# A change to a kernel

A Trainium2 kernel in raw Bass. Each change is traced through the code before it is run; then its result is given, and at the end why.

## The inputs

From the reference program:

~~~python
D_MODEL = 1024
BATCH = 1
SEQ = 512
DEPTH = 2
GRID_W = 64
CTX_LEN = 256
D_MIX = D_MODEL
GROUP_W = D_MIX // 4
HEAD_DIM = 64
NA_HEADS = GROUP_W // HEAD_DIM
NA_WIN_ROWS = 8
NA_WIN_COLS = 16
CONV_CH = GROUP_W
CONV_K = 31
GQA_Q_HEADS = GROUP_W // HEAD_DIM
GQA_KV_HEADS = GQA_Q_HEADS // 2
DIFF_HEADS = 4
DIFF_QK_DIM = GROUP_W // (2 * DIFF_HEADS)
DIFF_V_DIM = 2 * DIFF_QK_DIM
N_EXPERTS = 16
D_EXPERT = D_MODEL
EC_CAPACITY_FACTOR = 2
Q_BLOCK = 128
ROPE_BASE = 10000.0
EPS = 1e-6
IN_SPLITS = (
    NA_HEADS * HEAD_DIM, NA_HEADS * HEAD_DIM, NA_HEADS * HEAD_DIM,
    2 * CONV_CH,
    GQA_Q_HEADS * HEAD_DIM, GQA_KV_HEADS * HEAD_DIM, GQA_KV_HEADS * HEAD_DIM,
    2 * DIFF_HEADS * DIFF_QK_DIM, 2 * DIFF_HEADS * DIFF_QK_DIM, DIFF_HEADS * DIFF_V_DIM,
)
D_IN = sum(IN_SPLITS)
IN_OFFSETS = tuple(int(v) for v in np.cumsum(IN_SPLITS)[:-1])
kernel_name = "hybrid_parallel_group_diffusion_block"
~~~

The reference program's inputs, by name, type and shape:

~~~text
x: float32 [1, 512, 1024]
c: float32 [1, 1024]
ctx: float32 [1, 256, 1024]
c_ctx: float32 [1024]
norm1_g: float32 [2, 1024]
w_mod: float32 [2, 1024, 6144]
b_mod: float32 [2, 6144]
w_in: float32 [2, 1024, 2560]
na_rpb: float32 [2, 4, 15, 31]
conv_dw_w: float32 [2, 31, 256]
conv_dw_b: float32 [2, 256]
conv_ln_g: float32 [2, 256]
conv_ln_b: float32 [2, 256]
conv_pw_w: float32 [2, 256, 256]
conv_pw_b: float32 [2, 256]
gqa_qn_g: float32 [2, 64]
gqa_kn_g: float32 [2, 64]
diff_lq1: float32 [2, 32]
diff_lk1: float32 [2, 32]
diff_lq2: float32 [2, 32]
diff_lk2: float32 [2, 32]
diff_norm_g: float32 [2, 64]
w_out: float32 [2, 1024, 1024]
norm2_g: float32 [2, 1024]
w_router: float32 [2, 1024, 16]
w_gate: float32 [2, 16, 1024, 1024]
w_up: float32 [2, 16, 1024, 1024]
w_down: float32 [2, 16, 1024, 1024]
final_g: float32 [1024]
~~~

## The kernel

This version passes the check below. Parts that the changes do not touch are left out, as marked.

~~~python
from contextlib import ExitStack
import math
import numpy as np
import concourse.bass as bass
from concourse import mybir
F32 = mybir.dt.float32
I32 = mybir.dt.int32
U32 = mybir.dt.uint32
ALU = mybir.AluOpType
ACT = mybir.ActivationFunctionType
AX = mybir.AxisListType
P = 128
D = 1024
KD = D // P
LAT, CTX = 512, 256
TOK = LAT + CTX
TL, TC = LAT // P, CTX // P
# ... lines 18 to 32 left out
PAIRS = E // 2
# ... lines 34 to 49 left out
for _name, _n in (("ident", P), ("ones_d", P), ("ones_c", P), ("ones_h", P), ("swap32", P), ("swap16", P),
                  ("mask", MASK_N), ("eps", 1), ("pick", 4)):
# ... lines 52 to 67 left out
N_EX, N_PT = 8, 2
PT_AT = WORK_AT
EX_AT = PT_AT + N_PT * 2 * TOK
# ... lines 71 to 92 left out
def program(nc, a, out):
    ctx = ExitStack()
    with ctx:
        def sb(name, shape):
            return ctx.enter_context(nc.sbuf_tensor(name, shape, F32))
# ... lines 98 to 112 left out
        rsum = sb("rsum", [P, 16])
        rows_l = ctx.enter_context(nc.sbuf_tensor("rows_l", [P, PAIRS], I32))
        rows_c = ctx.enter_context(nc.sbuf_tensor("rows_c", [64, PAIRS], I32))
        add_l = ctx.enter_context(nc.sbuf_tensor("add_l", [64, E], I32))
# ... lines 117 to 122 stand in the diff
        def view(at, *shape, parts=P):
            n = int(np.prod(shape))
            v = arena[0:parts, at:at + n]
            if len(shape) == 2:
# ... lines 127 to 130 left out
        def sm(l, name):
            lo, hi = SMALL[name]
            return small[:, l, lo:hi]
        def cst(name, parts=P):
# ... lines 135 to 140 stand in the diff
        val = view(V_AT, 6, 640)
        acc, th, z = view(ACC_AT, 2, ACCW), view(TH_AT, 2, TOK), view(Z_AT, 2, ZW)
        a_raw = arena[:, ACC_AT:ACC_AT + 2 * TOK].rearrange("p (a b) -> p a b", b=TOK)
        tab = view(TAB_AT, 4, LAT)
# ... lines 145 to 148 left out
        ex = view(EX_AT, N_EX, TOK)
# ... lines 150 to 156 left out
        rk = view(RK_AT, 4, P, parts=TK)
        wrk, top = view(WRK_AT, LAT, parts=TK), view(VAL_AT, 64, parts=TK)
# ... lines 159 to 162 left out
        s_ctx, yc = view(XC_AT, CTX), view(EX_AT + 3 * TOK, D)
        y_two = u[:, :, :].rearrange("p k t -> p (k t)")[:, 4 * D:6 * D].rearrange("p (e d) -> p e d", d=D)
        yrl, yrc = y_two[0:64, :, :], y_two[64:96, :, :]
        y_back = u[:, :, :].rearrange("p k t -> p (k t)").rearrange("p (t d) -> p t d", d=D)
# ... lines 167 to 171 left out
        rank_t = view(SLOT_AT + 64, 64, parts=E).bitcast(U32)
        HE_L = (HE_AT, NINTH_AT + KD * BLK)
        he_of = [[view(HE_L[l] + i * KD * 64, KD, 64) for i in range(3 - l)] for l in range(LAYERS)]
        h_tok_of = [[view(at_ + i * 512, 512) for i in range(3 - l)] for l, at_ in enumerate((HTOK_AT, YL_AT))]
        xe_of = [[view(XE_AT + i * KD * 192, KD, 192) for i in range(2)], [view(HE_L[1] + 2 * KD * 64, KD, P)] * 2]
        assert HE_L[1] + 2 * KD * 64 + KD * P <= YL_AT
# ... lines 178 to 189 stand in the diff
                SINCE[n] = n_
                sig[n, 0] = sig[n, 1] = ctx.enter_context(nc.semaphore(n))
        def since(n, l):
            return l * SINCE[n]
        per_layer = "tap e_clear u_st e_s e_g e_xmm e_xev e_gu e_tanh e_h e_dn e_y e_sc e_acc self".split()
        for n in ("e_ht", "e_hev", "e_cgu"):
            sig[n] = ctx.enter_context(nc.semaphore(n))
        at_sem = {n: ctx.enter_context(nc.semaphore("at_" + n))
                  for n in "s_mm s_max s_exp s_rec p_norm t_mm t_act t_dve o_mm o_ev self s_half".split()}
# ... lines 199 to 201 left out
        def parts_of(l, second=False):
            both = [(0, LAT, 0), (LAT, CTX, 1)]
            return both[:1] if (l and second) else both
# ... lines 205 to 208 left out
        STREAM += [("bias", 0)] + [("mod", m) for m in range(8, 13)]
        STREAM += [("out", 0, 0), ("out", 0, 1)] + [("mod", m) for m in range(13, 2 * MOD_BLOCKS)]
        STREAMS = [STREAM, [("in", 1, b) for b in range(IN_BLOCKS)] + [("bias", 1)] + [("out", 1, b) for b in range(OUT_BLOCKS)]]
# ... lines 212 to 238 left out
        def values(i):
            return [("v", i, t) for t in range(TL + TC)]
# ... lines 241 to 245 left out
        P_STEPS += [("blk", 3), ("t", 10), ("c_mean",)] + values(1)[:3] + [("c_sq",)] + values(1)[3:5] + [("c_var",)]
# ... lines 247 to 285 left out
        for l in range(LAYERS):
            at_l = Attention()
            at_l.base = dict(totals)
            tiles = [("lat", t) for t in range(TL)] + [("ctx", t) for t in range(TC if l == 0 else 0)]
# ... lines 290 to 336 left out
        def _(sp):
# ... lines 338 to 349 left out
            for l in range(LAYERS):
                for key in STREAMS[l]:
# ... lines 352 to 355 left out
                    elif key[0] == "bias":
# ... lines 357 to 361 left out
                for j in range(12 * PAIRS):
# ... lines 363 to 369 left out
                    elif j < 9 and s == 6:
                        sp.wait_ge(sig["u_st", l], 16 * (TL + (TC if l == 0 else 0)))
                    elif j < 9 and s == 7:
                        sp.wait_ge(sig["ut_ev", l], since("ut_ev", l) + 2 * (TL + (TC if l == 0 else 0)))
                    fill(at["exp", l] + j, a["w_exp"][l, j // 12, j % 12])
            for k in range(KD):
                sp.wait_ge(sig["fin_out"], k + 1)
# ... lines 377 to 379 left out
        def _(pe):
# ... lines 381 to 409 left out
            def mod_pick(m, bank, tok, c0=256):
                pe.wait_ge(sig["mod_cp"], m + 1)
                for x in range(2):
                    mm = pe.matmul(ps[:, bank, c0 + 4 * x:c0 + 4 + 4 * x], tok[:, P * x:P * x + P], cst("pick"),
                                   start=True, stop=True)
                mm.then_inc(sig["mod_pk"], 1)
            def modulation(ms):
                for m in ms:
                    mod_products(m, mod_bank(m))
                    if m > ms[0]:
# ... lines 420 to 444 stand in the diff
                for step in P_STEPS:
                    what = step[0]
                    if what == "blk":
# ... lines 448 to 451 left out
                        if blk == 0:
                            pe.wait_ge(sig["n1_root", l], since("n1_root", l) + 1)
                    elif what == "t":
                        kind, _, ct, _ = T_TILES[step[1]]
                        if nt >= 2:
                            pe.wait_ge(sig["t_ev", l], since("t_ev", l) + nt - 1)
                        b = 2 * (nt % 2)
                        halves = [(0, LAT, b)] + ([(LAT, CTX, b + 1)] if t_width(l, kind) > LAT else [])
# ... lines 460 to 464 left out
                        nt += 1
                        pay()
                        now = (at["in", l, blk], sig["t_mm", l], since("t_mm", l) + nt)
                    elif what == "v":
                        _, c0, cn, _ = V_COLS[step[1]]
                        t = step[2]
                        if nv == 2 * (TL + TC):
# ... lines 472 to 474 left out
                        for k in range(KD):
                            if nv == 0:
                                pe.wait_ge(sig["n1_u", l], since("n1_u", l) + k + 1)
                            elif nv == TL:
# ... lines 479 to 489 left out
                    elif what == "c_mean":
                        pe.wait_ge(sig["tap", l], 2 * TAPS)
                        for j in range(2):
                            for t0, n, c in pc:
                                s0 = t0 + (2 * HALO if c else 0)
                                mm = pe.matmul(ps[:, 6 + c, 0:n], cst("ones_c"), acc[:, j, s0:s0 + n],
                                               start=j == 0, stop=j == 1)
                        mm.then_inc(sig["c_mean", l], 1)
                    elif what == "c_var":
                        pe.wait_ge(sig["c_sq", l], since("c_sq", l) + 2)
                        for j in range(2):
                            for t0, n, c in pc:
                                mm = pe.matmul(ps[:, 6 + c, 0:n], cst("ones_c"), tmp[j][:, t0:t0 + n],
                                               start=j == 0, stop=j == 1)
                        mm.then_inc(sig["c_var", l], 1)
                    elif what == "c_pw":
                        co = step[1]
                        if co == 0:
                            pe.wait_ge(sig["c_act", l], since("c_act", l) + 1)
# ... lines 509 to 557 left out
                for _, what, i in sorted(steps):
# ... lines 559 to 580 left out
                    elif what == "turn":
# ... lines 582 to 592 left out
                        for x, y in enumerate(blocks_):
                            p, e = at_l.heads[h0 + y // n]
                            mm = pe.transpose(ps[:, 3 + i % 4, P * x:P * x + P],
                                              ex[:, (2 * p + e) % N_EX, P * (y % n):P * (y % n) + P], cst("ident"))
# ... lines 597 to 620 left out
                wp = parts_of(0)[:2 - l]
                if l == 0:
                    pe.wait_ge(sig["mod_ev"], MOD_N[0])
                for i in range(2):
                    pe.wait_ge(sig["dn_sq", l], since("dn_sq", l) + i + 1)
                    for t0, n, c in wp:
                        mm = pe.matmul(ps[:, 2 * i + c, 0:n], cst("ones_h"), ex[:, i, t0:t0 + n], start=True, stop=True)
                    mm.then_inc(sig["dn_mm", l], 1)
                pe.wait_ge(sig["c_y", l], since("c_y", l) + 1)
                def out_products(i, ks):
                    for k in ks:
                        for t0, n, c in wp:
# ... lines 633 to 635 left out
                for i in range(KD):
# ... lines 637 to 645 left out
                    mm = out_products(i, range(6 if i < 2 else 0, KD))
                    mm.then_inc(sig["o_mm", l], 1)
                    pay()
                    if ct == 3:
# ... lines 650 to 662 stand in the diff
                        mod_products(m, 4 + m % 2)
                    pay()
                    for m in MOD_N:
                        mod_pick(m, 4 + m % 2, MOD_TOK["out"][m % 2])
                nt = TL + (TC if l == 0 else 0)
                wr = small[:, l, SMALL["router"][0]:SMALL["b_mod"][1]]
                for gs in ((0, 1), (2,))[:nt // 2 - 1]:
# ... lines 670 to 677 left out
                for x in range(2):
                    mm = pe.transpose(ps[:, 3, P * x:P * x + 16 * nt], rt[0:16 * nt, P * x:P * x + P],
                                      cst("ident", 16 * nt)[:, 0:16 * nt])
                mm.then_inc(sig["r_mm", l], 1)
# ... lines 682 to 684 left out
                for x in range(2 * nt):
                    if x == UT_FIRST:
                        pe.wait_ge(sig["r_aff", l], since("r_aff", l) + 1)
                        for t in range(nt):
                            mm = pe.transpose(ps[0:E, t // 4, P * (t % 4):P * (t % 4) + P], lg[:, t, :], cst("ident"))
                        mm.then_inc(sig["r_tr", l], 1)
                    if x >= 2:
                        pe.wait_ge(sig["ut_ev", l], since("ut_ev", l) + x - 1)
                    for y in range(4):
                        mm = pe.transpose(ps[:, 4 + x % 2, P * y:P * y + P],
                                          u[:, 4 * (x % 2) + y, P * (x // 2):P * (x // 2) + P], cst("ident"))
# ... lines 696 to 707 left out
                for x in range(4 if both else 2):
                    mm = pe.transpose(ps[:, 3, tk * x:tk * x + tk], rk[0:tk, x, :], cst("ident", tk)[:, 0:tk])
                mm.then_inc(sig["r_ptr", l], 1)
                pe.wait_ge(sig["ut_ev", l], since("ut_ev", l) + 2 * nt)
# ... lines 712 to 720 left out
                def gather(buf, cnt, groups=range(4)):
                    pe.wait_ge(sig["e_g", l], (cnt + 1) * (32 if both else 16))
                    for g0 in groups[::2]:
                        pe.wait_ge(sig["e_xev", l], cnt * 4 + g0)
                        for y in range(4):
                            d0, bank, c0 = P * (2 * g0 + y), 6 + y // 2, XW * (y % 2)
                            mm = pe.transpose(ps[:, bank, c0:c0 + P], xt[:, d0:d0 + P], cst("ident"))
# ... lines 728 to 756 left out
                def y_fill(n):
                    if n == 0:
                        pe.wait_ge(sig["y_back"], 16 * (TL + TC))
# ... lines 760 to 849 left out
                if both:
                    pe.wait_ge(sig["e_s", l], 1)
                    pe.wait_ge(sig["e_y", l], DN * PAIRS + DN // 2)
                    for dt in range(KD):
                        if dt == KD // 2:
                            pe.wait_ge(sig["e_y", l], DN * (PAIRS + 1))
                        pe.wait_ge(sig["e_acc", l], FILLS - 1 + dt)
# ... lines 857 to 866 stand in the diff
            act.activation(cond_t[:], cond[:], ACT.Tanh, scale=0.5).then_inc(sig["cond_tanh"], 1)
            def mod_copy(m, bank, tok):
                act.wait_ge(sig["mod_mm"], m + 1)
# ... lines 870 to 875 stand in the diff
                        if k >= 3:
                            act.wait_ge(sig["n2_add", l], since("n2_add", l) + k - 2)
                        act.activation(ex[:, k % 2 if k else 3, 0:t1], h[:, k, 0:t1], ACT.Square).then_inc(sig["n2_sq", l], 1)
                        continue
                    if k >= 2:
                        act.wait_ge(sig["n1_mm", l], since("n1_mm", l) + k - 1)
                    if l:
                        act.wait_ge(sig["e_acc", l - 1], FILLS + k + 1)
                    act.activation(ex[:, k % 2, 0:t1], h[:, k, 0:t1], ACT.Square).then_inc(sig["n1_sq", l], 1)
                if which == "n2":
# ... lines 886 to 892 stand in the diff
                if which == "n2" and l == 0:
                    for m in MOD_N:
                        mod_copy(m, 4 + m % 2, MOD_TOK["out"][m % 2])
                sh = 0 if which == "n1" else 24
                for t0, n, c in parts:
                    for k in range(KD):
                        act.wait_ge(sig[which + "_pre", l], since(which + "_pre", l) + KD * c + k + 1)
                        act.activation(u[:, k, t0:t0 + n], u[:, k, t0:t0 + n], ACT.Identity,
                                       bias=mod[:, l, sh + k, c:c + 1]).then_inc(sig[which + "_u", l], 1)
            for l in range(LAYERS):
# ... lines 903 to 906 left out
                norm("n1", l, parts_of(l))
                act.wait_ge(sig["n1_u", l], since("n1_u", l) + 2 * KD)
                nt = nv = 0
                pc = parts_of(0)[:2 - l]
                wc = pc[-1][0] + pc[-1][1]
                for step in P_STEPS:
                    what = step[0]
                    if what == "t":
                        kind, _, _, dst = T_TILES[step[1]]
                        wd = t_width(l, kind)
                        src = bank2(2 * (nt % 2), wd)
                        act.wait_ge(sig["t_mm", l], since("t_mm", l) + nt + 1)
# ... lines 919 to 922 left out
                        else:
                            scale = {"nq": HD ** -0.5, "dq": DQ ** -0.5}.get(kind, 1.0)
                            last = act.activation(qk[:, dst, 0:wd], src, ACT.Copy, scale=scale)
                        last.then_inc(sig["t_ev", l], 1)
                        nt += 1
# ... lines 928 to 933 left out
                    elif what == "c_sq":
                        act.wait_ge(sig["c_cent", l], since("c_cent", l) + 1)
# ... lines 936 to 940 left out
                    elif what == "c_var":
                        act.wait_ge(sig["c_var", l], since("c_var", l) + 1)
                        act.activation(tmp[2][:, 0:wc], bank2(6, wc), ACT.Sqrt,
                                       bias=cst("eps")).then_inc(sig["c_root", l], 1)
# ... lines 945 to 951 left out
                    elif what == "c_pw":
                        co = step[1]
                        act.wait_ge(sig["c_pw", l], since("c_pw", l) + co + 1)
                        act.activation(conv_y[:, co, 0:wc], bank2(6, wc), ACT.Identity, scale=0.5,
                                       bias=sm(l, "pw_b")[:, co:co + 1]).then_inc(sig["c_out", l], 1)
# ... lines 957 to 960 left out
                    elif what == "hn":
# ... lines 962 to 964 left out
                        act.activation(hn_tmp[i][:, 0:wd], bank2(HN_BANK[i], wd), ACT.Sqrt,
                                       bias=cst("eps")).then_inc(sig["hn_root", l], 1)
# ... lines 967 to 978 left out
                for _, what, i in sorted(steps):
# ... lines 980 to 983 left out
                    elif what == "exp":
                        kn = keys(at_l.pairs[i // 2])
                        act.wait_ge(s["s_max"], s0["units"] + i + 1)
                        act.activation(ex[:, i % N_EX, 0:kn], ex[:, i % N_EX, 0:kn], ACT.Exp, scale=-1.0,
                                       bias=negmax[:, i % 16:i % 16 + 1],
# ... lines 989 to 1004 left out
                for i in range(2):
                    act.activation(ex[:, i, 0:wc], u[:, 6 + i, 0:wc], ACT.Square).then_inc(sig["dn_sq", l], 1)
                for i in range(2):
                    act.wait_ge(sig["dn_mm", l], since("dn_mm", l) + i + 1)
                    act.activation(ex[:, i, 0:wc], bank2(2 * i, wc), ACT.Sqrt, bias=cst("eps")).then_inc(sig["dn_root", l], 1)
                act.wait_ge(sig["dn_done", l], since("dn_done", l) + 2)
                norm("n2", l, parts_of(l, True))
                nt = TL + (TC if l == 0 else 0)
                act.wait_ge(sig["r_cp", l], since("r_cp", l) + 1)
                act.activation(lg[:, 0:nt, :], lg[:, 0:nt, :], ACT.Exp).then_inc(sig["r_exp", l], 1)
                for x in range(2 * nt):
                    if x == UT_FIRST:
                        act.wait_ge(sig["r_tr", l], since("r_tr", l) + 1)
# ... lines 1018 to 1043 left out
                act.wait_ge(sig["ut_ev", l], since("ut_ev", l) + 2 * nt)
# ... lines 1045 to 1047 left out
                for pp in range(PAIRS // 2):
                    for half_p in range(2):
# ... lines 1050 to 1062 left out
                        def take_y(dh, i):
                            act.wait_ge(sig["e_dn", l], pp * (2 * DN) + DN * half_p + (DN // 2) * dh + i + 1)
                            final = both and 2 * pp + half_p + 1 == PAIRS
                            if both and dh == 0 and i == 0 and not final:
                                act.wait_ge(sig["e_addl"], pp * 64 + 32 * half_p)
                            elif both and dh == 0 and i == 2 and not final:
                                act.wait_ge(sig["e_addc"], pp * 64 + 32 * half_p)
                            elif not both:
                                act.wait_ge(sig["e_sc", l], pp * 16 + 8 * half_p)
                            for c in range(2):
                                c0 = 512 * dh + 256 * c
                                if final and i == 2:
# ... lines 1075 to 1079 left out
                                if both and i < 2 and not final:
# ... lines 1081 to 1083 left out
                                if both and not final:
# ... lines 1085 to 1103 left out
                            take_gather(1 - half_p, pp * 2 + half_p + 1, range(2))
                        for i in range(1, NI):
                            take_y(0, i)
                        if more:
# ... lines 1108 to 1120 stand in the diff
            def link(ins, key):
                selfs[key] = selfs.get(key, 0) + 1
                ins.then_inc(sig[key], 1)
                dve.wait_ge(sig[key], selfs[key])
            dve.wait_ge(sig["loaded"], 48)
            for l in range(LAYERS):
                lv = sm(l, "lam").rearrange("p (a b) -> p a b", b=DQ)
                for i in range(2):
                    dve.tensor_tensor_reduce(ex[:, i, 0:DQ], lv[:, 2 * i, :], lv[:, 2 * i + 1, :], 1.0, 0.0, ALU.mult,
# ... lines 1130 to 1132 left out
            link(dve.scalar_tensor_tensor(cond[:], cond_t[:], 1.0, cond[:], ALU.add, ALU.mult), "self0")
            link(dve.tensor_scalar(cond[:], cond[:], 0.5, None, ALU.mult), "self0")
            dve.tensor_copy(cond_w[:, :, :].rearrange("p k (r c) -> p k r c", c=2),
                            cond[:].unsqueeze(2).to_broadcast([P, KD, 16, 2])).then_inc(sig["cond_done"], 1)
# ... lines 1137 to 1156 left out
            def make_gain(l, i):
                g = sm(l, ("norm1", "norm2")[i]).rearrange("p (k c) -> p k c", c=2)
                dve.scalar_tensor_tensor(gain[:, i, :, :], mod[:, l, 24 * i + 8:24 * i + 16, :], 1.0, g, ALU.add,
                                         ALU.mult).then_inc(sig["gain_done"], 1)
                dve.wait_ge(sig["gain_done"], 2 * l + i + 1)
            def invert(l, part):
                t0, n, c = part
# ... lines 1164 to 1176 stand in the diff
                    dve.wait_ge(sig["n1_root", 0], 1)
                    for part in parts_of(0):
                        invert(0, part)
                    modulation(range(4))
# ... lines 1181 to 1184 left out
                norm("n1", l, parts_of(l), inverted=l == 0)
                link(dve.tensor_scalar(qn_s[:, 0:1], sm(l, "qn"), HD ** -0.5, None, ALU.mult), me)
                link(dve.tensor_scalar(qn_s[:, 1:2], sm(l, "dn"), 1.0 - LAM_INIT[l], None, ALU.mult), me)
# ... lines 1188 to 1194 left out
                pc = parts_of(0)[:2 - l]
                dve.wait_ge(sig["z_zero", l], since("z_zero", l) + 1)
                if l == 0:
                    dve.wait_ge(sig["y_zero"], 16)
                for j in range(2):
                    dve.wait_ge(sig["t_ev", l], since("t_ev", l) + place("t", 6 + j) + 1)
                    for t0, n, c in pc:
# ... lines 1202 to 1206 left out
                        last = dve.scalar_tensor_tensor(zj, tj, 1.0, aj, ALU.add, ALU.mult)
                    last.then_inc(sig["z_done", l], 1)
                n = ACCW if l == 0 else LAT
                taps = sm(l, "taps").rearrange("p (j t) -> p j t", t=TAPS)
                dve.wait_ge(sig["z_done", l], since("z_done", l) + 2)
                for j in range(2):
                    dve.tensor_scalar(acc[:, j, 0:n], z[:, j, 0:n], taps[:, j, 0:1], sm(l, "dw_b")[:, j:j + 1], ALU.mult,
                                      ALU.add).then_inc(sig["tap", l], 1)
                with dve.Fori(1, TAPS) as i:
                    for j in range(2):
                        dve.wait_ge(sig["tap", l], i * 2 + j - 1)
                        dve.scalar_tensor_tensor(acc[:, j, 0:n], z[:, j, bass.ds(i, n)], taps[:, j, bass.ds(i, 1)],
                                                 acc[:, j, 0:n], ALU.mult, ALU.add).then_inc(sig["tap", l], 1)
                dve.wait_ge(sig["c_mean", l], since("c_mean", l) + 1)
                for t0, n, c in pc:
                    s0 = t0 + (2 * HALO if c else 0)
                    last = dve.tensor_tensor(acc[:, :, s0:s0 + n], acc[:, :, s0:s0 + n],
                                             ps[:, 6 + c, 0:n].unsqueeze(1).to_broadcast([P, 2, n]), ALU.subtract)
                last.then_inc(sig["c_cent", l], 1)
                wc = pc[-1][0] + pc[-1][1]
                dve.wait_ge(sig["c_root", l], since("c_root", l) + 1)
                link(dve.reciprocal(tmp[2][:, 0:wc], tmp[2][:, 0:wc]), me)
                for j in range(2):
                    for t0, n, c in pc:
                        s0 = t0 + (2 * HALO if c else 0)
                        link(dve.scalar_tensor_tensor(acc[:, j, s0:s0 + n], acc[:, j, s0:s0 + n], sm(l, "ln_g")[:, j:j + 1],
                                                      tmp[2][:, t0:t0 + n], ALU.mult, ALU.mult), me)
                        last = dve.tensor_scalar(acc[:, j, s0:s0 + n], acc[:, j, s0:s0 + n], sm(l, "ln_b")[:, j:j + 1], None,
# ... lines 1235 to 1242 left out
                last.then_inc(sig["c_act", l], 1)
                def head_norm(i):
# ... lines 1245 to 1249 left out
                    dve.scalar_tensor_tensor(qk[:, tile, 0:wd], qk[:, tile, 0:wd], gcol, hn_tmp[i][:, 0:wd], ALU.mult,
                                             ALU.mult).then_inc(sig["hn_done", l], 1)
                def rotate(i):
# ... lines 1253 to 1255 left out
                    dve.tensor_tensor(t, ps[:, 2 * (i % 2), :], tab[:, tb + 1, :], ALU.mult).then_inc(sig["rp_done", l], 1)
# ... lines 1257 to 1284 left out
                for _, what, i in sorted(steps, key=lambda x: x[0]):
                    if what == "top":
# ... lines 1287 to 1298 left out
                        if kind == "N" and where == "lat":
                            if p < 8:
                                dve.wait_ge(sig["bias_done", l], since("bias_done", l) + 1)
# ... lines 1302 to 1310 left out
                        if i == 2 * last_biased + 1:
                            dve.wait_ge(s["s_max"], s0["units"] + i + 1)
                            dve.sem_inc(used[slot_of[at["bias", l]]], 1)
                    elif what == "inverse":
                        p, x = i
                        kind = at_l.pairs[p][0]
                        if kind == "D":
# ... lines 1318 to 1324 left out
                            dve.scalar_tensor_tensor(e0, e1, rsum[:, c + 1:c + 2], e0, ALU.mult, ALU.add).then_inc(s["s_rec"], 1)
                        else:
                            c = (2 * p + x) % 16
                            dve.wait_ge(s["s_exp"], s0["units"] + 2 * p + x + 1)
                            dve.reciprocal(rsum[:, c:c + 1], sums[:, c:c + 1]).then_inc(s["s_rec"], 1)
# ... lines 1330 to 1341 left out
                for i in range(2):
                    dve.wait_ge(sig["dn_root", l], since("dn_root", l) + i + 1)
                    link(dve.reciprocal(ex[:, i, 0:wc], ex[:, i, 0:wc]), me)
                    dve.scalar_tensor_tensor(u[:, 6 + i, 0:wc], u[:, 6 + i, 0:wc], qn_s[:, 1:2], ex[:, i, 0:wc], ALU.mult,
                                             ALU.mult).then_inc(sig["dn_done", l], 1)
                for i in range(KD):
# ... lines 1348 to 1352 left out
                    if 0 < i < KD - 1:
# ... lines 1354 to 1357 left out
                        dve.tensor_tensor(ex[:, 3, 0:wd], ex[:, 3, 0:wd], ex[:, i % 2, 0:wd], ALU.add).then_inc(sig["n2_add", l], 1)
# ... lines 1359 to 1366 left out
                nt = TL + (TC if l == 0 else 0)
                dve.wait_ge(sig["r_grp", l], since("r_grp", l) + 1)
                dve.tensor_copy(rt[0:16 * nt, :], ps[0:16 * nt, 2, 0:256]).then_inc(sig["r_cpy", l], 1)
                dve.wait_ge(sig["r_mm", l], since("r_mm", l) + 1)
# ... lines 1371 to 1376 left out
                dve.tensor_tensor(lgv, lgv, mx6[:, 0:nt].unsqueeze(2).to_broadcast([P, nt, E]),
                                  ALU.subtract).then_inc(sig["r_cp", l], 1)
                dve.wait_ge(sig["r_exp", l], since("r_exp", l) + 1)
                link(dve.tensor_reduce(mx6[:, 0:nt], lgv, AX.X, ALU.add), me)
                link(dve.reciprocal(mx6[:, 0:nt], mx6[:, 0:nt]), me)
                dve.tensor_tensor(lgv, lgv, mx6[:, 0:nt].unsqueeze(2).to_broadcast([P, nt, E]),
                                  ALU.mult).then_inc(sig["r_aff", l], 1)
# ... lines 1384 to 1428 left out
                else:
                    dve.wait_ge(sig["iota_ld"], 32)
# ... lines 1431 to 1439 left out
                for pp in range(PAIRS // 2):
                    for half_p in range(2):
# ... lines 1442 to 1445 left out
                        for i in range(NI):
                            dve.wait_ge(sig["e_tanh", l], pp * (2 * NI) + NI * half_p + i + 1)
                            dve.scalar_tensor_tensor(h_tok[i], h_tok[i], 1.0, ps[:, 2 * i, :], ALU.add,
                                                     ALU.mult).then_inc(sig["tap", l], 1)
# ... lines 1450 to 1455 left out
                            dve.scalar_tensor_tensor(h_tok[i], h_tok[i], gate, ps[:, 2 * i + 1, :], ALU.mult,
                                                     ALU.mult).then_inc(sig["e_h", l], 1)
                        if both and 2 * pp + half_p + 1 == PAIRS:
                            dve.wait_ge(sig["iota_ld"], 16)
                            dve.tensor_scalar(s_of[0], iota_of[0], slot_l[:, PAIRS - 1:PAIRS], None, ALU.is_equal)
                            dve.memset(yc[64:P, :], 0.0)
                            dve.tensor_scalar(s_ctx, iota_of[0][:, 0:CTX], slot_c[:, PAIRS - 1:PAIRS], None,
                                              ALU.is_equal).then_inc(sig["e_s", l], 1)
                        for dt in range(0 if both else KD):
                            dve.wait_ge(sig["e_sc", l], pp * 16 + 8 * half_p + dt + 1)
                            dve.scalar_tensor_tensor(h[:, dt, 0:LAT], ps[:, 6 + dt % 2, :], mod[:, l, 40 + dt, 0:1],
                                                     h[:, dt, 0:LAT], ALU.mult, ALU.add).then_inc(sig["e_acc", l], 1)
                def add_to(dt, c, src):
                    t0, n = ((0, LAT), (LAT, CTX))[c]
                    return dve.scalar_tensor_tensor(h[:, dt, t0:t0 + n], src, mod[:, l, 40 + dt, c:c + 1], h[:, dt, t0:t0 + n],
                                                    ALU.mult, ALU.add)
                for n in range(FILLS if both else 0):
# ... lines 1473 to 1475 left out
                    else:
                        for x in range(2):
                            last = add_to(2 * (n - KD) + x, 1, ps[:, 6 + n % 2, CTX * x:CTX * x + CTX])
# ... lines 1479 to 1481 left out
                for dt in range(KD if both else 0):
                    dve.wait_ge(sig["e_sc", l], FILLS + dt + 1)
                    add_to(dt, 0, ps[:, 6 + dt % 2, :])
# ... lines 1485 to 1494 stand in the diff
            for l in range(LAYERS):
                pool.wait_ge(sig["n1_pre", l], since("n1_pre", l) + 2 * KD)
                pool.memset(z[:, :, :], 0.0).then_inc(sig["z_zero", l], 1)
                if l == 0:
                    pool.wait_ge(sig["z_zero", l], 1)
                    zeros = arena[:, Z_AT:Z_AT + D].unsqueeze(1).to_broadcast([P, TL + TC, D])
                    pool.dma_start(y_rows.rearrange("(p t) d -> p t d", p=P), zeros).then_inc(sig["y_zero"], 16)
                pool.dma_start(tab[:, :, :], a["tables"]).then_inc(sig["tables", l], 16)
                pool.dma_start(pw[:], a["pw"][l]).then_inc(sig["layer_in", l], 16)
                n = at["bias", l]
                pool.wait_ge(filled[slot_of[n]], 16 * (turn_of[n] + 1))
                btv = bias_table(l).rearrange("p (h x r) -> p h x r", h=4, r=ROWS)
                for h4 in range(4):
                    last = pool.tensor_tensor(btv[:, h4, :, :], btv[:, h4, :, :],
                                              cst("mask").unsqueeze(2).to_broadcast([P, MASK_N, ROWS]), ALU.add)
                last.then_inc(sig["bias_done", l], 1)
                at_l, s, s0 = A[l], at_sem, A[l].base
                for hd, (p, x) in enumerate(at_l.heads):
# ... lines 1513 to 1515 left out
                    e0, c0 = ex[:, (2 * p + x) % N_EX, 0:kn], (2 * p + x) % 16
                    pool.tensor_scalar(e0, e0, rsum[:, c0:c0 + 1], None, ALU.mult).then_inc(s["p_norm"], 1)
                nt = TL + (TC if l == 0 else 0)
                pool.wait_ge(sig["n2_pre", l], since("n2_pre", l) + KD * len(parts_of(l, True)))
# ... lines 1520 to 1522 left out
                else:
                    pool.dma_start(iota, a["iota"]).then_inc(sig["iota_ld"], 16)
                pool.wait_ge(sig["u_st", l], 16 * nt)
# ... lines 1526 to 1535 left out
                def add_rows(p):
                    for e in range(2):
                        pool.wait_ge(sig["e_y", l], 6 * (p + 1) + 4 + e)
                        if p or e:
                            pool.wait_ge(sig["e_addl"], 16 * (2 * p + e))
                        pool.indirect_dma_start(y_rows[:, :], bass.IndirectOffsetOnAxis(add_l[:, 2 * p + e:2 * p + e + 1], 0),
                                                yrl[:, e, :], None, compute_op=ALU.add).then_inc(sig["e_addl"], 16)
                    for e in range(2):
                        pool.wait_ge(sig["e_y", l], 6 * (p + 1) + 6)
                        if p or e:
                            pool.wait_ge(sig["e_addc"], 16 * (2 * p + e))
                        pool.indirect_dma_start(y_rows[:, :], bass.IndirectOffsetOnAxis(add_c[:, 2 * p + e:2 * p + e + 1], 0),
                                                yrc[:, e, :], None, compute_op=ALU.add).then_inc(sig["e_addc"], 16)
                take_rows(0)
                if both:
                    pool.wait_ge(sig["r_slot", l], since("r_slot", l) + 1)
                    pool.wait_ge(sig["y_zero"], 16)
# ... lines 1553 to 1556 left out
                if both:
                    pool.wait_ge(sig["e_xmm", l], 4 * PAIRS)
                    pool.dma_start(iota_of[0], a["iota"]).then_inc(sig["iota_ld"], 16)
                    pool.wait_ge(sig["e_addl"], 32 * (PAIRS - 1))
                    pool.wait_ge(sig["e_addc"], 32 * (PAIRS - 1))
                    pool.wait_ge(used[7], turn_of[LAST_7] + 1)
                    for t in range(TL + TC):
                        pool.dma_start(y_back[:, t, :], y_rows[P * t:P * t + P, :]).then_inc(sig["y_back"], 16)
# ... lines 1565 to 1667 left out
~~~

## The check

Each version is built for the chip and then run in the instruction-level simulator with its race detector on. The run must end, and the outputs must be finite and agree with the reference within bounds. A version can fail by a data race, a semaphore race, a deadlock, NaN or inf, wrong values, a read of memory that it has not written, or a refusal by the build. The simulator fills memory that was never written with NaN and refuses most reads of bytes that still belong to an earlier tile.

## Change 1, to the kernel above

~~~diff
--- before.py
+++ after.py
@@ -117,6 +117,7 @@
         add_c = ctx.enter_context(nc.sbuf_tensor("add_c", [32, E], I32))
         ranks = ctx.enter_context(nc.sbuf_tensor("ranks", [TK, 64], U32))
         mx6 = sb("mx6", [P, 8])
+        inv_t = mx6
         ps = ctx.enter_context(nc.psum_tensor("ps", [P, 8, 512], F32))
         y_rows = nc.dram_tensor("y_rows", [TOK, D], F32, kind="Internal").ap()
         u_rows = nc.dram_tensor("u_rows", [TOK, D], F32, kind="Internal").ap()
@@ -135,6 +136,8 @@
             lo, hi = CONST[name]
             return const[0:parts, lo:hi]
         psf = ps[:, :, :].rearrange("p b n -> p (b n)")
+        def spread_to(c):
+            return ps[:, 0, CTX:CTX + CTX] if c else ps[:, 1, 0:LAT]
         def bank2(b, n=TOK):
             return psf[:, 512 * b:512 * b + n]
         qk = view(QK_AT, 11, TOK)
@@ -178,12 +181,12 @@
         filled = [ctx.enter_context(nc.semaphore(f"filled{s}")) for s in range(9)]
         used = [ctx.enter_context(nc.semaphore(f"used{s}")) for s in range(9)]
         names = ("loaded x_loaded stored cond_tanh cond_done mod_mm mod_cp mod_pk mod_ev self0 gain_done lam_dot lam_exp fin_mm fin_sq "
-                 "fin_root fin_rinv fin_out y_zero iota_ld y_back e_addl e_addc").split()
+                 "fin_root fin_rinv fin_rb fin_out y_zero iota_ld y_back e_addl e_addc").split()
         sig = {n: ctx.enter_context(nc.semaphore(n)) for n in names}
         SINCE = {}
         for names_, n_ in (("n1_sq n1_mm n2_sq o_mm o_ev", 8), ("n2_add", 6), ("n2_mm", 1), ("n1_pre n1_u n2_pre n2_u", 16), ("t_mm t_ev", 15),
                            ("v_mm v_ev", 18), ("z_done c_sq c_lin c_tanh c_pw c_out dn_sq dn_mm dn_root dn_done", 2),
-                           ("n1_root n2_root z_zero c_mean c_cent c_var c_root c_act bias_done r_mm r_cp r_exp r_aff r_tr "
+                           ("n1_root n1_inv n1_rb n2_root n2_inv n2_rb z_zero c_mean c_cent c_var c_root c_act bias_done r_mm r_cp r_exp r_aff r_tr "
                             "r_afft r_rank r_ptr r_rows r_slot c_y r_grp r_cpy", 1), ("tables layer_in", 16), ("hn_sq hn_mm hn_root hn_done", 3),
                            ("rp_mm rp_done rp_add", 7),   ("ut_mm ut_ev", 12)):
             for n in names_.split():
@@ -420,25 +423,38 @@
                         mod_pick(m - 1, mod_bank(m - 1), MOD_TOK["start"][(m - 1) % 4])
                 pay()
                 mod_pick(ms[-1], mod_bank(ms[-1]), MOD_TOK["start"][ms[-1] % 4])
-            def norm_sum(which, l, parts, ks=range(KD)):
+            def token_sums(squares, tiles, start, stop):
+                for t in range(tiles):
+                    mm = pe.matmul(ps[:, 0, 4 * t:4 * t + 4], squares[:, P * t:P * t + P], cst("ones_d")[:, 0:4],
+                                   start=start and t == 0, stop=stop and t == tiles - 1)
+                return mm
+            def norm_sum(l, ks=range(KD)):
                 for k in ks:
-                    pe.wait_ge(sig[which + "_sq", l], since(which + "_sq", l) + k + 1)
-                    for t0, n, c in parts:
+                    pe.wait_ge(sig["n1_sq", l], since("n1_sq", l) + k + 1)
+                    if l:
+                        mm = token_sums(ex[:, k % 2, :], TL + TC, k == 0, k == KD - 1)
+                    for t0, n, c in parts_of(0)[:0 if l else 2]:
                         mm = pe.matmul(ps[:, c, 0:n], cst("ones_d"), ex[:, k % 2, t0:t0 + n],
                                        start=k == 0, stop=k == KD - 1)
-                    mm.then_inc(sig[which + "_mm", l], 1)
+                    mm.then_inc(sig["n1_mm", l], 1)
             def final_sum(k):
                 pe.wait_ge(sig["fin_sq"], k + 1)
-                pe.matmul(ps[:, 0, :], cst("ones_d"), ex[:, k % 2, 0:LAT], start=k == 0,
-                          stop=k == KD - 1).then_inc(sig["fin_mm"], 1)
+                token_sums(ex[:, k % 2, :], TL, k == 0, k == KD - 1).then_inc(sig["fin_mm"], 1)
+            def spread(tiles):
+                for t in range(tiles):
+                    mm = pe.transpose(spread_to(t // TL)[:, P * (t % TL):P * (t % TL) + P],
+                                      inv_t[:, t:t + 1].to_broadcast([P, P]), cst("ident"))
+                return mm
             pe.wait_ge(sig["loaded"], 48)
             for l in range(LAYERS):
                 if l == 0:
-                    norm_sum("n1", l, parts_of(l))
+                    norm_sum(l)
                     pe.wait_ge(sig["cond_done"], 1)
                     modulation(range(4))
                 else:
                     pe.wait_ge(sig["e_acc", 0], FILLS + KD)
+                    pe.wait_ge(sig["n1_inv", l], since("n1_inv", l) + 1)
+                    spread(TL + TC).then_inc(sig["n1_rb", l], 1)
                 nt = nv = 0
                 pc = parts_of(0)[:2 - l]
                 now = None
@@ -650,13 +666,20 @@
                         owed.append((at["out", l, blk], sig["o_mm", l], since("o_mm", l) + i + 1))
                 pay()
                 pe.wait_ge(sig["n2_add", l], since("n2_add", l) + KD - 2)
-                for t0, n, c in wp:
+                for t0, n, c in wp[:0 if l else 2]:
                     pe.matmul(ps[:, c, 0:n], cst("ones_d"), ex[:, 3, t0:t0 + n], start=True, stop=False)
+                if l:
+                    token_sums(ex[:, 3, :], TL, True, False)
                 pe.wait_ge(sig["n2_sq", l], since("n2_sq", l) + KD)
-                for t0, n, c in wp:
+                for t0, n, c in wp[:0 if l else 2]:
                     mm = pe.matmul(ps[:, c, 0:n], cst("ones_d"), ex[:, (KD - 1) % 2, t0:t0 + n], start=False, stop=True)
+                if l:
+                    mm = token_sums(ex[:, (KD - 1) % 2, :], TL, False, True)
                 mm.then_inc(sig["n2_mm", l], 1)
                 pay()
+                if l:
+                    pe.wait_ge(sig["n2_inv", l], since("n2_inv", l) + 1)
+                    spread(TL).then_inc(sig["n2_rb", l], 1)
                 if l == 0:
                     pe.wait_ge(sig["o_ev", l], KD)
                     for m in MOD_N:
@@ -857,10 +880,12 @@
                         pe.matmul(ps[:, 2 + 2 * (dt % 2), 0:CTX], yc[:, P * dt:P * dt + P], s_ctx, start=True, stop=True)
                         pe.matmul(ps[:, 6 + dt % 2, :], yl[:, P * dt:P * dt + P], s_of[0], start=True,
                                   stop=True).then_inc(sig["e_sc", l], 1)
-                        norm_sum("n1", 1, parts_of(1), {4: (0, 1), 5: (2, 3), 6: (4,), 7: (5,)}.get(dt, ()))
-                    norm_sum("n1", 1, parts_of(1), (6, 7))
+                        norm_sum(1, {4: (0, 1), 5: (2, 3), 6: (4,), 7: (5,)}.get(dt, ()))
+                    norm_sum(1, (6, 7))
             for k in (KD - 2, KD - 1):
                 final_sum(k)
+            pe.wait_ge(sig["fin_rinv"], 1)
+            spread(TL).then_inc(sig["fin_rb"], 1)
         @block.scalar
         def _(act):
             act.wait_ge(sig["loaded"], 48)
@@ -870,6 +895,9 @@
                 act.activation(tok, ps[:, bank, 0:256], ACT.Copy).then_inc(sig["mod_cp"], 1)
             def norm(which, l, parts):
                 t1 = parts[-1][0] + parts[-1][1]
+                nt = t1 // P
+                if which == "n1" and l:
+                    act.activation(inv_t[:, 7:8], cst("eps"), ACT.Sqrt)
                 for k in range(KD):
                     if which == "n2":
                         act.wait_ge(sig["o_ev", l], since("o_ev", l) + k + 1)
@@ -886,7 +914,10 @@
                     act.wait_ge(sig["n2_mm", l], since("n2_mm", l) + 1)
                 else:
                     act.wait_ge(sig["n1_mm", l], since("n1_mm", l) + KD)
-                act.activation(ex[:, 2, 0:t1], bank2(0, t1), ACT.Sqrt, bias=cst("eps")).then_inc(sig[which + "_root", l], 1)
+                to, sums_ = ex[:, 2, 0:t1], bank2(0, t1)
+                if l:
+                    to, sums_ = inv_t[:, 0:nt], ps[:, 0, 0:4 * nt].rearrange("p (t x) -> p t x", x=4)[:, :, 0]
+                act.activation(to, sums_, ACT.Sqrt, bias=cst("eps")).then_inc(sig[which + "_root", l], 1)
                 if which == "n1" and l == 0:
                     for m in range(4):
                         mod_copy(m, mod_bank(m), MOD_TOK["start"][m])
@@ -1108,13 +1139,15 @@
                             take_gather(1 - half_p, pp * 2 + half_p + 1, range(2, 4))
                         for i in range(NI):
                             take_y(1, i)
+            act.activation(inv_t[:, 7:8], cst("eps"), ACT.Sqrt)
             for k in range(KD):
                 act.wait_ge(sig["e_acc", LAYERS - 1], 8 * (PAIRS - 1) + k + 1)
                 if k >= 2:
                     act.wait_ge(sig["fin_mm"], k - 1)
                 act.activation(ex[:, k % 2, 0:LAT], h[:, k, 0:LAT], ACT.Square).then_inc(sig["fin_sq"], 1)
             act.wait_ge(sig["fin_mm"], KD)
-            act.activation(ex[:, 2, 0:LAT], ps[:, 0, :], ACT.Sqrt, bias=cst("eps")).then_inc(sig["fin_root"], 1)
+            act.activation(inv_t[:, 0:TL], ps[:, 0, 0:4 * TL].rearrange("p (t x) -> p t x", x=4)[:, :, 0], ACT.Sqrt,
+                           bias=cst("eps")).then_inc(sig["fin_root"], 1)
         @block.vector
         def _(dve):
             selfs = {}
@@ -1164,13 +1197,18 @@
                 link(dve.reciprocal(ex[:, 2, t0:t0 + n], ex[:, 2, t0:t0 + n]), ("self", l))
             def norm(which, l, parts, inverted=False):
                 dve.wait_ge(sig[which + "_root", l], since(which + "_root", l) + 1)
+                if l:
+                    nt = (parts[-1][0] + parts[-1][1]) // P
+                    dve.reciprocal(inv_t[:, 0:nt], inv_t[:, 0:nt]).then_inc(sig[which + "_inv", l], 1)
+                    dve.wait_ge(sig[which + "_rb", l], since(which + "_rb", l) + 1)
                 i = 0 if which == "n1" else 1
                 for t0, n, c in parts:
-                    if not inverted:
+                    if not inverted and l == 0:
                         invert(l, (t0, n, c))
                     for k in range(KD):
                         dve.scalar_tensor_tensor(u[:, k, t0:t0 + n], h[:, k, t0:t0 + n], gain[:, i, k, c:c + 1],
-                                                 ex[:, 2, t0:t0 + n], ALU.mult, ALU.mult).then_inc(sig[which + "_pre", l], 1)
+                                                 spread_to(c) if l else ex[:, 2, t0:t0 + n], ALU.mult,
+                                                 ALU.mult).then_inc(sig[which + "_pre", l], 1)
             for l in range(LAYERS):
                 me = ("self", l)
                 if l == 0:
@@ -1485,10 +1523,10 @@
                     add_to(dt, 1, ps[:, 2 + 2 * (dt % 2), 0:CTX]).then_inc(sig["e_acc", l], 1)
                 dve.wait_ge(sig["e_acc", l], FILLS + KD if both else 8 * PAIRS)
             dve.wait_ge(sig["fin_root"], 1)
-            dve.reciprocal(ex[:, 2, 0:LAT], ex[:, 2, 0:LAT]).then_inc(sig["fin_rinv"], 1)
-            dve.wait_ge(sig["fin_rinv"], 1)
+            dve.reciprocal(inv_t[:, 0:TL], inv_t[:, 0:TL]).then_inc(sig["fin_rinv"], 1)
+            dve.wait_ge(sig["fin_rb"], 1)
             for k in range(KD):
-                dve.scalar_tensor_tensor(u[:, k, 0:LAT], h[:, k, 0:LAT], sm(0, "final")[:, k:k + 1], ex[:, 2, 0:LAT], ALU.mult,
+                dve.scalar_tensor_tensor(u[:, k, 0:LAT], h[:, k, 0:LAT], sm(0, "final")[:, k:k + 1], spread_to(0), ALU.mult,
                                          ALU.mult).then_inc(sig["fin_out"], 1)
         @block.gpsimd
         def _(pool):
~~~

### Trace

1. Hunks in order.
- `inv_t = mx6`: a second name for the [128, 8] SBUF tile.
- `spread_to(c)`: bank 1 columns 0:512 for c=0, bank 0 columns 256:512 for c=1.
- Names: `fin_rb` is added to the flat list; `n1_inv n1_rb n2_inv n2_rb` join the `SINCE` group of 1.
- PE: `token_sums`, a reworked `norm_sum`, `final_sum`, `spread`; the layer-1 entry gets a wait on `n1_inv` and a `spread`.
- PE in n2: token sums and a spread for l=1 only.
- PE tail: new `norm_sum` calls, plus a wait on `fin_rinv` and `spread(TL)`.
- ACT: a one-column Sqrt into `inv_t[:, 7:8]`; for l=1 the root goes to `inv_t[:, 0:nt]`; the final root does likewise.
- DVE: for l=1 a reciprocal of `inv_t`, a `_rb` wait, and `spread_to(c)` as the PSUM operand; the final scaling likewise.

2. Token sums. `token_sums` runs `pe.matmul(ps[:, 0, 4 * t:4 * t + 4], squares[:, P * t:P * t + P], ...)`. The stationary operand is [128, 128] and the moving one is [128, 4], so the output is [128 tokens, 4]. With k=0, t=0 has start set; t=1..5 have it clear. Does t=1 add to stale data? The Trainium skill's PSUM page says that `first_mm` clears the bits of the whole 2 KiB bank on the written quadrants, and that a matmul without it overwrites where the bit is clear. M is 128, so all four quadrants are cleared and t=1..5 overwrite. At k=3 every tile adds; at k=7, t=5 stops. The products placed between them in the tail write banks 2, 4, 6 and 7, so none clears bank 0. The sums are sound.

3. ACT root. `ps[:, 0, 0:4 * nt].rearrange("p (t x) -> p t x", x=4)[:, :, 0]` is [128, nt] with step 4. For l=1 n1, nt is 6; for n2 and the final norm it is 4. ScalarE may read PSUM, and the step is a whole number of fp32 elements. The output `inv_t[:, 0:nt]` has the same shape. Columns 0..5 and the warm-up column 7 do not overlap.

4. Does `inv_t` collide with `mx6` as the router uses it? The printed router lines touch `mx6[:, 0:nt]` on DVE before `r_aff`. Layer 1's n1 root comes after layer 0's `e_acc`, far behind `r_aff`. In n2 of layer 1, DVE waits for `n2_rb` before its router work, so PE has read `inv_t` by then. Lines 1371 to 1376 are left out; the visible uses do not collide.

5. Spread. `pe.transpose(spread_to(t // TL)[...], inv_t[:, t:t + 1].to_broadcast([P, P]), cst("ident"))` gives out[i, j] = inv[j]. Tiles 0..3 fill bank 1 columns 0:512; tiles 4 and 5 fill bank 0 columns 256:512. The sums sit in bank 0 columns 0:24, which ACT has read before `n1_root`. DVE then reads one SBUF tensor, `h`, and one PSUM tensor; the skill's PSUM page allows at most one tensor input from PSUM to a VectorE instruction. The shapes 512 and 256 fit `n`.

6. New counters. Which value does PE wait for at layer 1? The line is `pe.wait_ge(sig["n1_inv", l], since("n1_inv", l) + 1)`. The definitions are `SINCE[n] = n_`, `sig[n, 0] = sig[n, 1] = ctx.enter_context(nc.semaphore(n))` and `return l * SINCE[n]`. Both layers share one semaphore, and the group carries 1, so since("n1_inv", 1) = 1 and the wait is for 2.

7. Who increments `n1_inv`? Only the new DVE line `dve.reciprocal(inv_t[:, 0:nt], inv_t[:, 0:nt]).then_inc(sig[which + "_inv", l], 1)`, which sits under `if l:`. At l=0 `norm("n1", 0, ...)` skips it, and layer 0 inverts through `invert`, whose link raises `("self", l)`. The name is new in this diff, so no unchanged line, printed or left out, can raise it by that key. Count: layer 0 leaves it at 0; layer 1 raises it to 1. The wait for 2 is never met.

8. What follows at layer 1? ACT computes the root and raises `n1_root` to 2, which DVE's wait for 1 + 1 meets because layer 0 also raised it. DVE does the reciprocal, `n1_inv` becomes 1, and DVE waits for `n1_rb` >= since("n1_rb", 1) + 1 = 2. PE stands at `n1_inv` >= 2 before `spread(TL + TC).then_inc(sig["n1_rb", l], 1)`. Both engines stop; ACT then waits for `n1_pre`, which DVE never raises. Even if PE passed, one increment of `n1_rb` would leave DVE waiting for 2.

9. Could a reset or a first-layer spread rescue it? PE's spread is in the `else` of `if l == 0`, and its n2 spread is under `if l:`. The names `n2_inv` and `n2_rb` have the same count: one increment each against a wait for 2. The final pair is different: `fin_rinv` and `fin_rb` are flat names with waits for 1, and each is raised once, so that path would be consistent.

10. Remaining places. In layer 1, PE's `t` tiles write banks 0 to 3, where DVE would be reading the spread. The order of the first `P_STEPS` and the banks of `v` are left out, so that hazard stays open. It lies behind the stop in any case.

11. Weighing. Layer 0 keeps its wide sums and its old inversion, so it should run to the end. The sums, transposes and operands are legal as printed. The layer-1 entry has a certain fault on every schedule: waits offset by a layer-0 count that layer 0 never makes. The possible bank overlap in layer 1 comes later and depends on unseen lines. The forecast is a hang at the start of layer 1, with PE at `n1_inv` >= 2 and DVE at `n1_rb` >= 2.

Verdict before the run: it deadlocks (chance of passing: 3 in 100).

### Result

The version deadlocked.

~~~text
DeadlockException: Deadlock detected!
simulate(): machine quiescent with 42 timeline(s) still parked — deadlock:
  core 0 I-13299: parked on SemWait { wait: SyncWait { sync_type: semaphore, id: 149, ant_name: Some("n1_pre"), wait_mode: sem_ge_imm, wait_value: Some(17), wait_reg: None }, receive_overhead_ns: 8 }
  core 0 I-15347: parked on SemWait { wait: SyncWait { sync_type: semaphore, id: 169, ant_name: Some("n1_rb"), wait_mode: sem_ge_imm, wait_value: Some(2), wait_reg: None }, receive_overhead_ns: 7 }
[cut]
~~~

## Trying a fix

Steps 7 to 9 found it: `n1_rb` is parked at 2 though only layer 1 raises it, and the `n1_pre` wait for 17 follows. The repair can give `n1_inv`, `n1_rb`, `n2_inv` and `n2_rb` a layer-0 count of 0; their `SINCE` entry mends every wait at once.

~~~diff
--- before.py
+++ after.py
@@ -187,5 +187,6 @@
         for names_, n_ in (("n1_sq n1_mm n2_sq o_mm o_ev", 8), ("n2_add", 6), ("n2_mm", 1), ("n1_pre n1_u n2_pre n2_u", 16), ("t_mm t_ev", 15),
                            ("v_mm v_ev", 18), ("z_done c_sq c_lin c_tanh c_pw c_out dn_sq dn_mm dn_root dn_done", 2),
-                           ("n1_root n1_inv n1_rb n2_root n2_inv n2_rb z_zero c_mean c_cent c_var c_root c_act bias_done r_mm r_cp r_exp r_aff r_tr "
+                           ("n1_inv n1_rb n2_inv n2_rb", 0),
+                           ("n1_root n2_root z_zero c_mean c_cent c_var c_root c_act bias_done r_mm r_cp r_exp r_aff r_tr "
                             "r_afft r_rank r_ptr r_rows r_slot c_y r_grp r_cpy", 1), ("tables layer_in", 16), ("hn_sq hn_mm hn_root hn_done", 3),
                            ("rp_mm rp_done rp_add", 7),   ("ut_mm ut_ev", 12)):
~~~

With a count of 0 the four waits of layer 1 ask for 1, which the one reciprocal or spread of each norm supplies, so the cycle between PE and DVE opens. The semaphores and their number stay the same. The risk is what the stop hid: DVE now reads banks 0 and 1 during `n1_pre`, and the first products of layer 1 could write them. The `n1_u` waits of the value products likely cover that, so a pass is likely. Chance of passing: 82 in 100.

The patched version passed the check.

The run confirms that a layer-0 count of 0 opens the stop at both norms of layer 1; it was not run on a chip. The patch cures the fault: each wait still follows the one increment it needs, and nothing of the change is given up. That the `n1_u` waits guard banks 0 and 1 is not borne out by the printed lines. Before product `k` of the first value tile, PE waits for only `since("n1_u", l) + k + 1`, so that tile can start while DVE still reads both banks. What keeps it off the spread would have to be its bank or its place in `P_STEPS`, and both are left out; the pass shows only that the simulator found no conflict. No other printed place needs mending.

## Why change 1 failed

The rule is that a wait must not exceed the increments that can be made before it; it comes from the code's arithmetic. Before the change DVE inverted the root itself, and the offset wait for `n1_root` was sound because ACT raises it once in each layer. A chip would stall too: the Trainium skill's page on debugging hangs names unsatisfiable semaphore waits as a cause of hangs (not run).

The trace in hindsight. The forecast was right. Steps 6 to 8 decided it, and step 9 names the same fault in `n2_inv` and `n2_rb`, which the failing run never reached; the patched version mends them with the same entry. Step 10 left open a bank overlap between DVE's reads of the spread and PE's `t` tiles, resting on left-out `P_STEPS`; the patched version keeps the spread and passed, so the simulator did not object, and the chip is not settled. Step 4 rested partly on left-out router lines.

To carry over. When a semaphore shared by two layers is given a per-layer offset, count its increments in the earlier layer: if they stand under a condition that skips that layer, the offset wait is never met unless other increments before it make up the difference.
